# Gated convolution, windowed attention with sinks, and two SwiGLU feed-forward layers

A Trainium2 kernel in Tile, and a series of changes to it. Each change is traced through the code, then its result is given.

The kernel runs a gated convolution, a feed-forward layer, windowed attention and a second feed-forward layer over 512 tokens held as four row tiles. Most fp32 operands are split into a high and a low float32r part by a ScalarE copy and a subtraction on VectorE or GpSimd, and `mm3` sums three TensorE products in PSUM. Half of the convolution's output projection and most feed-forward products use a seven-product block scheme (chains X, Y and Z), many of whose summed weights are accumulated into HBM tiles by GpSimd DMAs that `sum_on` and `issue` start at labelled points. Weights arrive by DMA through `wraw`, split copies live in `wsp` and `big`, and the eight PSUM banks are shared by `ps_mm`, `ps_sc` and `ps_pt`. Blocks under `tc.manual_schedule` keep the written order on the compute engines, and the framework derives semaphores from reads and writes of tiles.

## The inputs

The reference program's inputs, by name, type and shape:

~~~text
x: float32 [1, 512, 1024]
a_pre_norm: float32 [1, 1024]
a_w_in: float32 [1, 1024, 3072]
a_conv_w: float32 [1, 3, 1024]
a_w_out: float32 [1, 1024, 1024]
a_post_norm: float32 [1, 1024]
ffn_pre_norm: float32 [2, 1024]
ffn_w_gate_up: float32 [2, 1024, 5632]
ffn_w_down: float32 [2, 2816, 1024]
ffn_post_norm: float32 [2, 1024]
kv_norm: float32 [1024]
w_kv: float32 [1024, 512]
b_pre_norm: float32 [1, 1024]
b_w_q: float32 [1, 1024, 1024]
b_sinks: float32 [1, 16]
b_w_o: float32 [1, 1024, 1024]
b_post_norm: float32 [1, 1024]
~~~

## The kernel

This version passes the check below. Parts that the changes do not touch are left out, as marked.

~~~python
from contextlib import ExitStack
import numpy as np
import concourse.bass as bass
import concourse.tile as tile
from concourse import mybir
from concourse._compat import with_exitstack
from concourse.masks import make_identity
F32 = mybir.dt.float32
F32R = mybir.dt.float32r
AF = mybir.ActivationFunctionType
ALU = mybir.AluOpType
PSUM = bass.MemoryType.PSUM
P = 128
D = 1024
S = 512
KT = D // P
F = 2816
NF = F // P
ROUNDS = [(0, 6), (6, 12), (12, 18), (18, 22)]
PLAIN = 2
ADDED = (1, 2, 3, 4, 5, 7)
BEGIN = {
    "c0": "g00", "c1": "g01", "c3": "g02", "c4": "d00", "c6": "g03", "o0": "g04", "o1": "d01",
    "0f1": "g05", "0p0": "g06", "0p1": "d02", "0p2": "g07", "0p3": "g08", "0p4": "g09",
    "a0": "g10", "a1": "g11", "a3": "g12", "a4": "d10", "a6": "g13", "a7": "g14", "a8": "d11",
    "1f0": "g15", "1f1": "g16", "1p0": "d12", "1p2": "g17", "1p3": "g18", "1p4": "g19",
}
CONV = (
    "c2 u2 b2 c3 u3 b3 c4 u4 b4 c5 u5 P1 P5 b5 P6 P3 c6 P7 P2 u6 P4 b6 w0 c7 u7 w1 b7 w2 w3"
)
LAST = (9, 7, 5, 3)
WARM = 9
LEAD = 2
LINE_LEAD = 3
EARLY_IN, REST_IN = 2, 0
ORDER = (
    "R- T0 g0 S0 O- T1 Q0 M0 Q1 Z0 P0 P1 S1 T2 L0 Q2 L1 G M1 E00 E01 T3 H- Q3 P2 P3 E10 E11 Z1 z0 K W0 L2 L3 A A A N0 W1 W2 N1 W3 g1 z1"
)
STEP = {
    "S": "scores", "M": "maxima", "E": "exponents", "N": "normalise", "T": "turn", "P": "high",
    "L": "low", "W": "weigh", "O": "out", "Q": "project", "R": "rotate", "H": "split",
    "G": "weights", "Z": "project", "z": "out",
}
N_SLOT, N_WIDE, N_RAW, N_W = 43, 14, 7, 4
EARLY = 4
HD = 64
NH = 16
NKV = 4
NB = 4
EPS = 1e-6
G_APRE, G_KV, G_BPRE = 0, 8, 16
G_FPRE = (24, 32)
G_CONV = 40
N_GAIN = 64
B_CONV, B_ATT, B_FFN = 0, 1, (2, 3)
# ... lines 56 to 76 left out
):
    nc = tc.nc
    E = mybir.EngineType
    ALL = {E.PE, E.DVE, E.Activation, E.Pool}
    const = ctx.enter_context(tc.tile_pool(name="const", bufs=1))
    big = ctx.enter_context(tc.tile_pool(name="big", bufs=N_SLOT))
    wides = ctx.enter_context(tc.tile_pool(name="wides", bufs=N_WIDE))
    wraw = ctx.enter_context(tc.tile_pool(name="wraw", bufs=N_RAW))
    wsp = ctx.enter_context(tc.tile_pool(name="wsp", bufs=N_W))
    small = ctx.enter_context(tc.tile_pool(name="small", bufs=3))
    hbm = ctx.enter_context(tc.tile_pool(name="hbm", bufs=1, space=bass.MemoryType.DRAM))
    ps_mm = ctx.enter_context(tc.tile_pool(name="ps_mm", bufs=4, space=PSUM))
    ps_sc = ctx.enter_context(tc.tile_pool(name="ps_sc", bufs=2, space=PSUM))
    ps_pt = ctx.enter_context(tc.tile_pool(name="ps_pt", bufs=2, space=PSUM))
    uid = [0]
    def name(s):
        uid[0] += 1
        return f"{s}_{uid[0]}"
    def slot(s, dt=F32, w=S):
        return big.tile([P, w], dt, tag="slot", name=name(s), padded_shape=[P, S])
    def wide(s, dt=F32):
        return wides.tile([P, D], dt, tag="wide", name=name(s))
    def halves(s, dt=F32):
        w = wide(s, dt)
        return w[:, :S], w[:, S:]
    turn = [0]
    def bank(s, pool=None):
        if pool is None:
            pool = (ps_mm, ps_sc, ps_mm, ps_pt)[turn[0] % 4]
            turn[0] += 1
        return pool.tile([P, S], F32, tag="bank", name=name(s))
    gt = const.tile([P, N_GAIN], F32, name="gt")
    ident = const.tile([P, P], F32, name="ident")
    make_identity(nc, ident)
    ones = const.tile([P, P], F32, name="ones")
    nc.vector.memset(ones, 1.0)
    ones_r = const.tile([P, P], F32R, name="ones_r")
    nc.vector.memset(ones_r.bitcast(F32), 1.0)
    mhalf = const.tile([P, 4], F32, name="mhalf")
    nc.vector.memset(mhalf, -0.5)
    mask = const.tile([P, 2 * P], F32, name="mask")
    snk = const.tile([P, NH], F32, name="snk")
    nsnk = const.tile([P, NH], F32, name="nsnk")
    hs = [None] * NB
    kept = [hbm.tile([P, D], F32, name=f"kept{t}") for t in range(NB)]
    def g(col, k):
        return gt[:, col + k : col + k + 1]
    def fetch(src, n=D):
        raw = wraw.tile([P, D], F32, tag="raw", name=name("raw"))
        dst = raw[:, :n]
        if len(src.shape) == 3:
            src, dst = src.rearrange("k p c -> p k c"), dst.rearrange("p (k c) -> p k c", c=S)
        nc.sync.dma_start(dst, src)
        return raw
    class Two:
        def __init__(self, s, dt):
            self.of = [slot(s, dt) for _ in range(2)]
        def __getitem__(self, at):
            h = at[1].start // S
            return self.of[h][:, at[1].start - h * S : at[1].stop - h * S]
    def split_weights(src, raw=None, slots=False):
# ... lines 138 to 147 left out
        hi = wsp.tile([P, D], F32R, tag="whi", name=name("whi"))
        lo = wsp.tile([P, D], F32R, tag="wlo", name=name("wlo"))
        nc.scalar.activation(hi, raw, AF.Copy)
        nc.vector.tensor_tensor(out=lo, in0=raw, in1=hi.bitcast(F32), op=ALU.subtract)
        return hi, lo
    def mm3(out, whi, wlo, xhi, xlo, start, stop, **kw):
        nc.tensor.matmul(out, whi, xlo, start=start, stop=False, **kw)
        nc.tensor.matmul(out, whi, xhi, start=False, stop=False, **kw)
        nc.tensor.matmul(out, wlo, xhi, start=False, stop=stop, **kw)
    def project(ps, w, x, c0=0, c1=S):
        whi, wlo = w
        for k in range(KT):
            kk = slice(k * P, (k + 1) * P)
            mm3(ps[:, c0:c1], whi[:, kk], wlo[:, kk], x[k][0][:, c0:c1], x[k][1][:, c0:c1],
                k == 0, k == KT - 1)
    def unit(ps, t, ws, x, ks, n, k0=0, c0=0, c1=S):
        tk = slice(t * P, (t + 1) * P)
        for k in ks:
            w = ws[k // 2]
            kk = slice((k % 2) * S + c0, (k % 2) * S + c1)
            mm3(ps, x[k0 + k][0][:, tk], x[k0 + k][1][:, tk], w[0][:, kk], w[1][:, kk],
                k == 0, k == n - 1)
    xt = [halves("xt") for _ in range(KT // 2)]
    xt = [xt[k // 2][k % 2] for k in range(KT)]
    first = [wraw.tile([P, D], F32, tag="raw", name=name("raw")) for _ in range(3)]
    def piece(queue, i, c0, c1):
        queue.dma_start(first[i][:, c0:c1], w_in[0, i, :, c0:c1])
    nc.scalar.dma_start(gt, gains)
    nc.sync.dma_start(xt[0], xT[0])
    piece(nc.sync, 0, 0, 384)
    piece(nc.scalar, 0, 384, 768)
    nc.sync.dma_start(xt[1], xT[1])
    nc.sync.dma_start(xt[2], xT[2])
    piece(nc.sync, 0, 768, D)
    piece(nc.sync, 1, 0, S)
    nc.sync.dma_start(xt[3], xT[3])
    piece(nc.sync, 1, S, D)
    nc.sync.dma_start(xt[4], xT[4])
    piece(nc.sync, 2, 0, S)
    nc.sync.dma_start(xt[5], xT[5])
    piece(nc.sync, 2, S, D)
    nc.sync.dma_start(xt[6], xT[6])
    nc.sync.dma_start(xt[7], xT[7])
    later = [fetch(w_in[1, t]) for t in range(min(3, N_RAW - 3))]
    class Update:
        def __init__(self, mix, gain, gpres):
            self.mix, self.gpres, self.gain = mix, gpres, gain
            self.s, self.v, self.r = (
                small.tile([P, n], F32, tag=tag, name=name(tag))
                for tag, n in (("us", 12), ("uv", 8), ("ur", 8))
            )
            self.x = [[None] * KT for _ in gpres]
            self.xn, self.banks, self.parts = {}, {}, {}
            self.leaves = False
        def load(self, queue=nc.sync):
            self.G, self.junk = wide("G"), wide("junk")
            queue.dma_start(self.G, behind[self.gain].partition_broadcast(P))
        def take(self, t, half, ps):
            m = self.mix[t][:, half * S : (half + 1) * S]
            nc.vector.tensor_tensor(out=m, in0=ps, in1=m, op=ALU.add)
        def square_mix(self, t, half):
            m = self.mix[t][:, half * S : (half + 1) * S]
            i = 2 * t + half
            nc.scalar.activation(self.junk[:, :S], m, AF.Square, scale=1 / 32,
                                 accum_out=self.s[:, i : i + 1])
# ... lines 213 to 234 left out
        def mean(self, t):
# ... lines 236 to 239 left out
            nc.gpsimd.tensor_tensor(out=self.r[:, t : t + 1], in0=self.v[:, t : t + 1],
                                    in1=mhalf[:, :1], op=ALU.pow)
        def update(self, t, c0=0, c1=D):
            c = slice(c0, c1)
            nc.vector.scalar_tensor_tensor(
                out=hs[t][:, c], in0=self.mix[t][:, c], scalar=self.r[:, t : t + 1],
                in1=hs[t][:, c], op0=ALU.mult, op1=ALU.add,
            )
            if self.leaves:
                nc.sync.dma_start(kept[t], hs[t])
        def square(self, t):
            nc.scalar.activation(self.junk, hs[t], AF.Square, scale=1 / 32,
                                 accum_out=self.s[:, 8 + t : 9 + t])
# ... lines 253 to 260 left out
        def norm(self, t):
            self.xn[t] = wide("xn")
            nc.scalar.activation(self.xn[t], hs[t], AF.Copy, scale=self.r[:, 4 + t : 5 + t])
# ... lines 264 to 273 left out
        def split(self, n, f, hf):
            if self.x[n][f] is None:
                self.x[n][f] = (slot("xhi", F32R), slot("xlo", F32R))
            hi, lo = self.x[n][f]
            c = slice(hf * 256, (hf + 1) * 256)
            src = self.banks[f % 4, hf][:, (f // 4) * 256 : (f // 4 + 1) * 256]
            nc.scalar.activation(hi[:, c], src, AF.Copy, scale=g(self.gpres[n], f))
            nc.vector.scalar_tensor_tensor(
                out=lo[:, c], in0=src, scalar=g(self.gpres[n], f), in1=hi[:, c].bitcast(F32),
                op0=ALU.mult, op1=ALU.subtract,
            )
        def keep(self, b, hf, vector=False):
            for i in range(2):
                if (i, hf, b // 2) not in self.parts:
# ... lines 288 to 296 left out
        def factors(self):
            x = self.x[0]
            made = {p: [] for p in range(1, 8)}
            for p, k0, c in ((1, 0, 0), (2, 4, 0), (3, 4, 256)):
                made[p] = [[a[:, c : c + 256] for a in x[k0 + k]] for k in range(4)]
            for j in range(2):
                q11, q21, q12, q22 = (self.parts[i, hf, j] for hf in range(2) for i in range(2))
                nc.vector.tensor_tensor(out=q11, in0=q11, in1=q12, op=ALU.subtract)
                nc.vector.tensor_tensor(out=q12, in0=q22, in1=q12, op=ALU.subtract)
                nc.vector.scalar_tensor_tensor(out=q22, in0=q22, scalar=-1.0, in1=q11,
                                               op0=ALU.mult, op1=ALU.subtract)
                nc.vector.scalar_tensor_tensor(out=q21, in0=q22, scalar=-1.0, in1=q21,
                                               op0=ALU.mult, op1=ALU.subtract)
                for p, q in ((6, q22), (5, q11), (7, q12), (4, q21)):
                    hi, lo = halves("xt", F32R)
                    nc.scalar.activation(hi, q, AF.Copy)
                    nc.vector.tensor_tensor(out=lo, in0=q, in1=hi.bitcast(F32),
                                            op=ALU.subtract)
                    made[p] += [[a[:, c : c + 256] for a in (hi, lo)] for c in (0, 256)]
            return made
    class Ahead:
        def __init__(self, srcs):
            self.srcs, self.raws, self.ready = list(srcs), [], []
            self.fetch(2)
        def fetch(self, n):
            for _ in range(n):
                if self.srcs:
                    self.raws.append(fetch(self.srcs.pop(0)))
        def slots(self):
            self.ready.append(split_weights(None, self.raws.pop(0), True))
            self.fetch(1)
        def hi(self):
            raw = self.raws.pop(0)
            hi = wsp.tile([P, D], F32R, tag="whi", name=name("whi"))
            lo = wsp.tile([P, D], F32R, tag="wlo", name=name("wlo"))
            nc.scalar.activation(hi, raw, AF.Copy)
            self.begun = raw, hi, lo
        def lo(self):
# ... lines 335 to 337 left out
            self.fetch(1)
        def one(self):
            self.hi()
            self.lo()
    class Raw:
        def __init__(self, *srcs):
            self.srcs = srcs
            self.widths = [s.shape[0] * S if len(s.shape) == 3 else D for s in srcs]
            self.n = sum(self.widths)
        def fetch(self):
            self.tile, c = wraw.tile([P, D], F32, tag="raw", name=name("raw")), 0
            for src, n in zip(self.srcs, self.widths):
                dst = self.tile[:, c : c + n]
                if len(src.shape) == 3:
                    src, dst = (src.rearrange("k p c -> p k c"),
                                dst.rearrange("p (k c) -> p k c", c=S))
                nc.sync.dma_start(dst, src)
                c += n
    class Job:
        alone = slots = False
        begun = None
        def __init__(self, raws, run, then=None, make=None):
            self.raws, self.run, self.then, self.make = raws, run, then, make
        def add(self):
            if self.make:
                raw = self.raws[0].tile
                nc.vector.tensor_tensor(out=raw, in0=raw, in1=self.raws[1].tile, op=ALU.add)
        def prepare(self):
# ... lines 366 to 372 left out
            hi = wsp.tile([P, D], F32R, tag="whi", name=name("whi"))
            lo = wsp.tile([P, D], F32R, tag="wlo", name=name("wlo"))
# ... lines 375 to 377 left out
            self.w = hi, lo
    def in_line(jobs, late, paced=True):
        raws = []
        for j, job in enumerate(jobs):
# ... lines 382 to 407 left out
    class Sums:
        def __init__(self, blocks, shape, every=True):
            self.blocks = blocks
            n = 4 if every else 2
            self.sums = [hbm.tile(shape, F32, name=name("hsum")) for _ in range(n)]
            a, b, c, d = blocks
            ab, ac, *rest = self.sums
            self.steps = [[(ab, a, None), (ac, a, None)], [(ab, b, ALU.add), (ac, c, ALU.add)]]
            if every:
                abc, abcd = rest
                self.steps[0] += [(abc, c, None), (abcd, d, None)]
                self.steps += [[(abc, ab, ALU.add)], [(abcd, abc, ALU.add)]]
        def step(self):
            issues.extend(self.steps.pop(0))
    issues = []
    def issue(n, behind=None):
        for dst, src, op in issues[:n]:
            if len(dst.shape) == 3:
                dst, src = (t.rearrange("k (a b) c -> (k a) (b c)", b=4) for t in (dst, src))
            else:
                dst, src = (t.rearrange("(a b) c -> a (b c)", b=2) for t in (dst, src))
            kw = {} if op is None else {"accum_op": op}
            made = tc.keep_in_program_order(
                nc.gpsimd.dma_start(dst, src, max_dma_last_dim=4 * 4 * S, **kw))
            if behind is not None:
                tc.add_manual_dep(
                    made.ins, behind.ins.name, mybir.DependencyInfo(
                        mybir.DependencyClass.Sync, mybir.DependencyReason.DATA),
                    reason="pace")
        del issues[:n]
# ... lines 438 to 446 left out
    summing = []
    def sum_on(at):
        issue(len(issues))
        if at in BEGIN:
            summing.append(sums_of[BEGIN[at]])
        for x in summing:
            x.step()
        summing[:] = [x for x in summing if x.steps]
    def pair_sums(gr, to):
        v = gr.rearrange("p (k r i c) -> p k r i c", k=2, r=2, i=2)
        a11, a21, a12, a22 = v[:, 0, :, 0], v[:, 0, :, 1], v[:, 1, :, 0], v[:, 1, :, 1]
# ... lines 458 to 463 left out
        to.append(t)
        def first():
            nc.scalar.activation(h, a11, AF.Copy)
            nc.vector.tensor_tensor(out=lo, in0=a11, in1=h.bitcast(F32), op=ALU.subtract)
        def add(p, q, u, v, w):
            nc.vector.tensor_tensor(out=p, in0=u, in1=v, op=ALU.subtract)
            nc.vector.scalar_tensor_tensor(out=q, in0=p if w is a11 else s2, scalar=-1.0,
                                           in1=w, op0=ALU.mult, op1=ALU.subtract)
        def split(src):
            hi, lo = slot("ahi", F32R), slot("alo", F32R)
            nc.scalar.activation(hi, src, AF.Copy)
            nc.vector.tensor_tensor(out=lo, in0=src, in1=hi.bitcast(F32), op=ALU.subtract)
            t.append((hi, lo))
        parts = [first, lambda: add(s1, s2, a22, a21, a11), lambda: add(s3, s4, a11, a21, a12)]
        return parts + [lambda src=src: split(src) for src in (*sums, gr[:, S:])]
    def left(t, p, r):
# ... lines 480 to 482 left out
        return [x[:, c * P : (c + 1) * P] for x in t[n]]
    def seven(acts, n, mix, first):
        banks, left_of = {}, {p: n for p in range(1, 8)}
        chain = {1: "X", 6: "X", 7: "X", 4: "X", 5: "Z", 3: "Z", 2: "Y"}
# ... lines 487 to 518 left out
    cols = small.tile([P, 4], F32, tag="cols", name=name("cols"))
    ws = [[wsp.tile([P, D], F32R, tag=tag, name=name(tag)) for tag in ("whi", "wlo")]
          for _ in range(3)]
    begun = [[bank("pcub", ps_mm if 3 * f + i < 4 else ps_sc) for i in range(3)]
             for f in range(2)]
    sums = small.tile([P, 4], F32, tag="sums", name=name("sums"))
    squares = wide("squares")
    def square(b):
        nc.scalar.activation(squares, hs[b], AF.Square, scale=1 / 32,
                             accum_out=sums[:, b : b + 1])
    with tc.manual_schedule(engines=ALL):
        warm = small.tile([P, 1], F32, tag="warm", name=name("warm"))
        nc.scalar.activation(warm, ones[:, 0:1], AF.Copy)
        idle = bank("idle", ps_pt)
        for _ in range(WARM):
            nc.tensor.matmul(idle[:, :P], ones, ones, start=True, stop=True)
        def first_hi(i, c0, c1):
            nc.scalar.activation(ws[i][0][:, c0:c1], first[i][:, c0:c1], AF.Copy)
        def first_lo(i, c0, c1):
            nc.vector.tensor_tensor(out=ws[i][1][:, c0:c1], in0=first[i][:, c0:c1],
                                    in1=ws[i][0][:, c0:c1].bitcast(F32), op=ALU.subtract)
        def token_hi(k):
            nc.scalar.activation(xs[k][0], xt[k], AF.Copy, scale=g(G_APRE, k))
        def token_lo(k):
            nc.vector.scalar_tensor_tensor(
                out=xs[k][1], in0=xt[k], scalar=g(G_APRE, k), in1=xs[k][0].bitcast(F32),
                op0=ALU.mult, op1=ALU.subtract,
            )
        FIRST = {0: [(0, 0, P), (0, P, 384)], 1: [(0, 384, 768)], 2: [(0, 768, D), (1, 0, S)],
                 4: [(1, S, D)], 5: [(2, 0, S)], 6: [(2, S, D)]}
        for k in range(KT):
            pieces = FIRST.get(k, [])
            token_hi(k)
            for p in pieces:
                first_hi(*p)
            for p in pieces:
                first_lo(*p)
            token_lo(k)
            for i in range(3):
                for t in range(3):
                    n = 3 * k + t
                    whi, wlo = (w[:, n % KT * P : (n % KT + 1) * P] for w in ws[n // KT])
                    nc.tensor.matmul(begun[0][t], (whi, wlo, whi)[i], xs[k][i == 2],
                                     start=k == i == 0, stop=k == KT - 1 and i == 2)
        later += [fetch(w_in[1, t]) for t in range(len(later), 3)]
        for b in range(NB):
            hs[b] = wide("h")
            nc.sync.dma_start(hs[b], x[b])
        nc.sync.dma_start(mask, tables[:, 2 * S :])
        nc.sync.dma_start(snk, sinks.partition_broadcast(P))
        ws = [split_weights(None, raw, True) for raw in later[:2]]
        square(0)
        square(1)
        ws.append(split_weights(None, later[2], True))
        square(2)
        square(3)
        project(begun[1][0], ws[0], xs)
        v = small.tile([P, 4], F32, tag="v", name=name("v"))
        nc.vector.tensor_scalar(out=v, in0=sums, scalar1=EPS, scalar2=None, op0=ALU.add)
# ... lines 578 to 594 left out
    def conv(f, pc=None, pu=None, pb=None):
# ... lines 596 to 599 left out
        if f < KT // 2:
            if f % 2 == 0:
                both.append(wide("yy"))
            y = both[-1][:, f % 2 * S : (f % 2 + 1) * S]
        def first(pc):
            nc.vector.tensor_tensor(out=cr, in0=pc, in1=rows, op=ALU.mult)
        def second(pu):
            nc.vector.tensor_tensor(out=ur, in0=pu, in1=rows, op=ALU.mult)
            eng.tensor_tensor(out=cu, in0=cr, in1=ur, op=ALU.mult)
# ... lines 609 to 619 left out
        def split():
            hi, lo = slot("yhi", F32R), slot("ylo", F32R)
            nc.scalar.activation(hi, y, AF.Copy)
            nc.vector.tensor_tensor(out=lo, in0=y, in1=hi.bitcast(F32), op=ALU.subtract)
            ys.append((hi, lo))
        def end():
            if f >= KT // 2:
                return [split, lambda: res.load(nc.scalar)] if f == KT - 2 else [split]
            if f % 2 == 0:
                return []
            p = pair_sums(both[-1], acts)
            return [lambda i=i: (p[i](), p[i + 1]()) for i in (0, 2, 4)]
        return first, second, taps, third, end
    def conv_jobs(f, pools):
        pss, steps_of = [], []
        def run(i):
            def products(job):
                if i == 0:
                    steps_of.extend(conv(f))
                pss.append(bank("pcub", pools[i]))
                project(pss[i], job.w, xs)
            return products
        def then(i):
            def steps():
                first, second, taps, third, end = steps_of
                if i < 2:
                    (first, second)[i](pss[i])
                    if i == 0:
                        return []
                    if f == KT - 1:
                        taps()
                        return []
                    return [taps]
                sum_on(f"c{f}")
                issue(len(issues))
                parts = [lambda: third(pss[2])] + end()
                if f == KT - 1:
                    for part in parts:
                        part()
                    return []
                return parts
            return steps
        return [Job([Raw(w_in[f, i])], run(i), then(i)) for i in range(3)]
    with tc.manual_schedule(engines=ALL):
# ... lines 664 to 685 left out
        for n in range(4):
            line[f"w{n}"] = closing = Job([Raw(w_out[n // 2, n % 2])], None)
            closing.slots = True
        in_line([line[n] for n in CONV.split()], late, False)
        ws = [line[f"w{n}"].w for n in range(4)]
    def tile_done(res, t, square=True):
        if t > 0:
            res.mean2(t - 1)
        res.scale(t, 0)
        res.mean(t)
        if t > 0:
            res.norm(t - 1)
        res.scale(t, 1)
        res.update(t)
        if square:
            res.square(t)
    def close(ws, x, k0, res, ahead, then=None, each=2):
        n = len(x) - k0
        def part(ps, t, half, ks):
            unit(ps, t, ws[len(ws) // 2 * half :], x, ks, n, k0)
        begun = [bank("pmix", ps_mm) for _ in range(2)]
        for half in range(2):
            part(begun[half], 0, half, range(n - 1))
            for _ in range(each if half == 0 or each > 1 else 0):
                ahead.one()
        for t in range(NB):
            for half in range(2):
                if t == 0:
                    ps = begun[half]
                    part(ps, t, half, range(n - 1, n))
                else:
                    ps = bank("pmix", ps_mm)
                    if (t, half) == (NB - 1, 1):
                        part(ps, t, half, range(2))
                        for b in range(4):
                            res.turn(b, (0, 1))
                        part(ps, t, half, range(2, n))
                        for f in range(4):
                            res.split(0, f, 0)
                        res.square_mix(t, 0)
                        res.square(NB - 2)
                        res.scale(t, 0)
                    else:
                        part(ps, t, half, range(n))
                res.take(t, half, ps)
                if (t, half) != (NB - 1, 0):
                    res.square_mix(t, half)
            if t < NB - 1:
                tile_done(res, t, square=t < NB - 2)
            if t == 0 and then:
                then()
    def last_tile(res, pieces, ahead=None):
        def some(i):
            for n, *f in pieces[i]:
                if n == "keep":
                    res.keep(f[0], 0, f[1])
                elif n == "weights":
                    ahead.slots()
                else:
                    res.split(n, f[0], 0)
        res.mean2(2)
        res.norm(2)
        res.mean(3)
        res.scale(3, 1)
        some(0)
        res.update(3)
        some(1)
        res.square(3)
        some(2)
        res.mean2(3)
        some(3)
        res.norm(3)
        some(4)
    def project_first(pss, ws, x, then):
        for hf in range(2):
            c = slice(hf * 256, (hf + 1) * 256)
            for ks in ((0, 1), *((k,) for k in range(2, KT))):
                for ps, (whi, wlo) in zip(pss, ws):
                    for k in ks:
                        kk = slice(k * P, (k + 1) * P)
                        mm3(ps[:, c], whi[:, kk], wlo[:, kk],
                            x[k][0][:, c], x[k][1][:, c], k == 0, k == KT - 1)
                for k in ks:
                    then(hf, k)
    def first_weights(l):
        return ([w_gu[l, f, j] for f in range(2) for j in range(2)]
                + [w_gb[l, 0, b] for b in range(2)])
    sum_on("o0")
    issue(len(issues))
    ahead = Ahead(first_weights(0))
    with tc.manual_schedule(engines=ALL):
        def sums_on():
            sum_on("o1")
            issue(len(issues))
        close(ws, ys, 0, res, ahead, sums_on)
    def ffn(l, before, ahead, gain, gpres, following):
        xs = before.x[0]
        pair = []
        def gate_pair(pg, pu):
            if not pair:
                pair.append(wide("gr"))
            j = len(pair) - 1
            pair.append(None)
            gr = pair[0][:, j * S : (j + 1) * S]
            nc.scalar.activation(gr, pg, AF.Silu)
            nc.vector.tensor_tensor(out=gr, in0=pu, in1=gr, op=ALU.mult)
            if j == 0:
                return
# ... lines 794 to 796 left out
        def gate_jobs(q, factors, out, to, then):
            sums = sums_of[f"g{l}{q}"]
            a21, a22, a11, a12 = (Raw(b) for b in sums.blocks)
            s1, s3, *rest = (Raw(b) for b in sums.sums)
            raws = {1: [a11], 2: [a12], 5: [s1], 7: [s3], 4: [a22]}
            if rest:
                raws[6], raws[3] = ([r] for r in rest)
            else:
                raws[6], raws[3] = [a11, s1], [a12, a11]
            chain = {1: "X", 6: "X", 7: "X", 4: "X", 5: "Z", 3: "Z", 2: "Y"}
            pools = {"X": ps_mm, "Y": ps_pt, "Z": ps_sc}
            split = {}
            if q == 0:
                pools = {"X": ps_sc, "Y": ps_pt, "Z": ps_mm}
                raws[1], raws[2] = [], []
                split = {1: ahead.ready[4], 2: ahead.ready[5]}
            banks, kept = {}, []
            def take(p):
                x, y, z = (banks.get(c) for c in "XYZ")
                st, u, gr = kept
                g0, g1 = (gr.rearrange("p (e h c) -> p e h c", e=2, h=2)[:, :, h]
                          for h in range(2))
                def tiles(a):
                    return a.rearrange("p (e c) -> p e c", e=2)
                if p in (1, 6):
                    nc.scalar.activation(st, x, AF.Copy)
                elif p == 2:
                    nc.vector.tensor_tensor(out=g0, in0=tiles(y), in1=tiles(st), op=ALU.add)
                elif p == 5:
                    nc.scalar.activation(u, z, AF.Copy)
                elif p == 7:
                    nc.vector.tensor_tensor(out=u, in0=x, in1=u, op=ALU.add)
                elif p == 3:
                    nc.vector.tensor_tensor(out=g1, in0=tiles(z), in1=tiles(st), op=ALU.add)
                else:
                    for g, m in ((g0, x), (g1, u)):
                        nc.vector.scalar_tensor_tensor(out=g, in0=tiles(m), scalar=-1.0, in1=g,
                                                       op0=ALU.mult, op1=ALU.mult)
            def run(p):
                def products(job):
                    if not kept:
                        kept.extend([slot("st"), slot("st"), wide("gr")])
                    whi, wlo = split[p] if p in split else job.w
                    c = chain[p]
                    opened = c not in banks
                    if opened:
                        banks[c] = bank("g" + c.lower(), pools[c])
                    for e in range(2):
                        for k in range(4):
                            kk = slice(e * S + k * P, e * S + (k + 1) * P)
                            mm3(banks[c][:, e * 256 : (e + 1) * 256], whi[:, kk], wlo[:, kk],
                                *factors[p][k], opened and e == k == 0,
                                e == 1 and k == 3 and p in (2, 3, 4), skip_group_check=True)
                    take(p)
                return products
            def gate():
                nc.scalar.activation(kept[2], kept[2], AF.Silu)
            def end():
                late = out(kept[2], to)
                then()
                return late
            return [Job(raws[p], run(p), {3: gate, 4: end}.get(p), len(raws[p]) > 1)
                    for p in (1, 2, 6, 5, 7, 3, 4)]
        def pair_acts(gr, to):
            for c in (0, S):
                hi, lo = slot("ahi", F32R), slot("alo", F32R)
                nc.scalar.activation(hi, gr[:, c : c + S], AF.Copy)
                nc.vector.tensor_tensor(out=lo, in0=gr[:, c : c + S], in1=hi.bitcast(F32),
                                        op=ALU.subtract)
                to.append((hi, lo))
        def down_jobs(kps, acts, first, sums, then):
            cs = [range(i, min(i + 2, len(kps))) for i in range(0, len(kps), 2)]
            b12, b11, b22, b21 = sums.blocks
# ... lines 870 to 878 left out
            def run(parts):
                def products(job):
                    at = 0
                    for p, c in parts:
                        product(p, cs[c], *(w[:, at : at + S * len(cs[c])] for w in job.w))
                        at += S * len(cs[c])
                return products
# ... lines 886 to 894 left out
        with tc.manual_schedule(engines=ALL):
            last_tile(before, [
                [(0, 4)], [(0, 5), ("keep", 0, False), ("weights",)],
                [], [("keep", 1, True), (0, 6), (0, 7), ("keep", 3, True)],
                [("keep", 2, False), ("weights",)]], ahead)
            def then(hf, k):
                if hf == 0 and k in (5, 6):
                    for b in ((0, 1), (2, 3))[k - 5]:
                        before.turn(b, (2,))
                if hf == 0 and k == 6:
                    for b in range(4):
                        before.turn(b, (3,))
                    for f in range(KT):
                        before.split(0, f, 1)
                    for b in range(4):
                        before.keep(b, 1)
                if hf == 1 and k == 1:
                    factors.update(before.factors())
                if hf == 1 and k == 3:
                    sum_on(f"{l}f0")
# ... lines 915 to 936 left out
            def weights(half, j):
                return w_dn[l, half : 4 - half : 3 - 2 * half, f0 // 2 + j]
# ... lines 939 to 1001 left out
    def rope(ps, eng):
        sh = slot("sh")
        nc.vector.stream_shuffle(sh, ps, swap)
        a = slot("ra")
        nc.vector.tensor_tensor(out=a, in0=ps, in1=ctab, op=ALU.mult)
        eng.tensor_tensor(out=sh, in0=sh, in1=stab, op=ALU.mult)
        eng.tensor_tensor(out=a, in0=a, in1=sh, op=ALU.add)
        return a
    def rope_split(a, eng):
        hi, lo = slot("rhi", F32R), slot("rlo", F32R)
        nc.scalar.activation(hi, a, AF.Copy)
        eng.tensor_tensor(out=lo, in0=a, in1=hi.bitcast(F32), op=ALU.subtract)
        return hi, lo
    class Queries:
        def __init__(self, t):
            self.t = t
            self.ps = None
        def weights(self):
            self.w = split_weights(w_q[self.t])
# ... lines 1021 to 1027 left out
        def rotate(self, eng=nc.gpsimd):
            self.rot = rope(self.ps, eng)
        def split(self, eng=nc.gpsimd):
            self.hi, self.lo = rope_split(self.rot, eng)
    class Heads:
        def __init__(self, t):
            self.t = t
            self.pss, self.pe, self.nm, self.sums, self.turned = {}, {}, {}, {}, {}
# ... lines 1036 to 1052 left out
        def maxima(self, half):
            pss = self.pss[half]
            nm = small.tile([P, 2, 2], F32, tag="nm", name=name("nm"))
# ... lines 1056 to 1066 left out
        def exponents(self, half, i):
            pe, nm = self.pe[half], self.nm[half]
            if i == 0:
                se = small.tile([P, 2, 2], F32, tag="se", name=name("se"))
                rs = small.tile([P, 2, 2], F32, tag="rs", name=name("rs"))
# ... lines 1072 to 1083 left out
        def normalise(self, half):
# ... lines 1085 to 1087 left out
            rd = small.tile([P, 2, 2], F32, tag="rd", name=name("rd"))
# ... lines 1089 to 1130 left out
        def out(self):
            hi, lo = slot("ohi", F32R), slot("olo", F32R)
            nc.scalar.activation(hi, self.po, AF.Copy)
            nc.vector.tensor_tensor(out=lo, in0=self.po, in1=hi.bitcast(F32), op=ALU.subtract)
            at.append((hi, lo))
    class Early:
        def __init__(self, u):
            self.half, self.t = u // NB, u % NB
# ... lines 1139 to 1141 left out
        def out(self):
            if self.half == 0:
                mix_o[self.t] = wide("mixo")
            nc.scalar.activation(mix_o[self.t][:, self.half * S : (self.half + 1) * S], self.ps,
                                 AF.Copy)
# ... lines 1147 to 1152 left out
    with tc.manual_schedule(engines=ALL):
# ... lines 1154 to 1196 left out
        for j in range(NB):
            nc.scalar.activation(dst[j][0], src[j], AF.Copy)
        for j in range(NB):
            nc.vector.tensor_tensor(out=dst[j][1], in0=src[j], in1=dst[j][0].bitcast(F32),
                                    op=ALU.subtract)
    with tc.manual_schedule(engines=ALL):
        sum_on("a0")
        for i in range(KT + 2):
            if i == KT:
                res = Update(mix_o, B_ATT, [G_FPRE[1]])
                res.leaves = True
                ahead = Ahead(first_weights(1))
            if i == KT + 1:
                res.load()
            for c in ORDER.split():
                if c == "A":
                    if i == KT:
                        ahead.one()
                    continue
                if c == "K":
                    if i == 2:
                        ks.append(rope_split(rope(pk[1], nc.gpsimd), nc.gpsimd))
                    continue
                late = c.endswith("-")
                op, n = c[0], [int(d) for d in c[1:].rstrip("-")]
                t = i - late
                if op == "g":
                    u = 2 * (t - EARLY - 1) + n[0]
                    if u in (-2, -1, 2, 3):
                        j = u + 2 if u < 0 else u
                        early_w.append(split_weights(w_o[j // 2, j % 2], slots=j >= EARLY_IN))
                    continue
                if op in "SMENTPLWO":
                    t -= op in "TPLWO"
                    of = hp
                elif op in "QRH":
                    t += LEAD
                    of = qs
                elif op == "G":
                    t += LEAD + 1
                    of = qs
                    if KT <= t < KT + 4:
                        j = t - KT
                        rest_w.append(split_weights(w_o[j // 2, 2 + j % 2], slots=j >= REST_IN))
                else:
                    t = 2 * (t - EARLY - 1) + n.pop(0)
                    of = early
                if 0 <= t < len(of) and not (op in "RH" and t < LEAD - 1):
                    getattr(of[t], STEP[op])(*n)
                if op in "RH" and i <= KT:
                    issue(len(issues) // 2 if op == "R" else len(issues))
            if i <= KT:
                sum_on(f"a{i + 1}")
        close(rest_w, at, EARLY, res, ahead, lambda: sum_on(f"a{KT + 2}"), 1)
    ffn(1, res, ahead, B_FFN[1], [], [])
def _lay_out(x, a_pre_norm, a_w_in, a_conv_w, a_w_out, a_post_norm, ffn_pre_norm,
             ffn_w_gate_up, ffn_w_down, ffn_post_norm, kv_norm, w_kv, b_pre_norm, b_w_q,
             b_sinks, b_w_o, b_post_norm):
    c = np.ascontiguousarray
    def cols(v):
        return np.asarray(v).reshape(KT, P).T
    def stationary(w, n):
        w = np.asarray(w)
        k = w.shape[0] // P
        return w.reshape(k, P, n, P).transpose(2, 1, 0, 3).reshape(n, P, k * P)
    heads = np.arange(NH).reshape(NKV // 2, 2, NH // NKV).transpose(0, 2, 1).ravel()
    wq = np.asarray(b_w_q[0]).reshape(D, NH, HD)[:, heads].reshape(D, NH * HD)
    wo = np.asarray(b_w_o[0]).reshape(NH, HD, D)[heads].reshape(NH * HD, D)
    def moving(w):
        w = np.asarray(w)
        return w.reshape(-1, 2, P, 2, S).transpose(3, 0, 2, 1, 4).reshape(2, -1, P, 2 * S)
    def blocks(w):
        w = np.asarray(w).reshape(-1, 2, P, 2, S).transpose(1, 3, 0, 2, 4)
        return np.stack([w[0, 0], w[0, 1], w[1, 1], w[1, 0]])
# ... lines 1271 to 1283 left out
        tables[b : b + half, S : 2 * S] = -np.sin(ang)
        tables[b + half : b + 2 * half, S : 2 * S] = np.sin(ang)
    qi, kj = np.arange(P)[:, None], np.arange(2 * P)[None, :]
    diff = P + qi - kj
    tables[:, 2 * S :] = np.where((diff >= 0) & (diff < P), 0.0, -1e30)
    wi = stationary(a_w_in[0], 3 * KT).reshape(3, KT, P, D)
    wi = c(wi[[1, 2, 0]].transpose(1, 0, 2, 3))
    wi[0] = wi[0].reshape(3, P, KT, P).transpose(2, 0, 1, 3).reshape(3, KT, P, P).transpose(
        0, 2, 1, 3).reshape(3, P, D)
    gu = np.stack([stationary(ffn_w_gate_up[l], 2 * NF).reshape(2, NF, P, D) for l in range(2)])
    gu = gu.transpose(0, 2, 1, 3, 4)
    gb = gu[:, PLAIN:].reshape(2, -1, 2, 2, P, 2, S).transpose(0, 1, 3, 5, 4, 2, 6)
    gb = gb.reshape(2, -1, 4, P, D)
    kv = np.asarray(w_kv)
    return {
        "xT": c(np.asarray(x)[0].T.reshape(KT, P, S)),
        "x": c(np.asarray(x)[0].reshape(NB, P, D)),
        "gains": c(gains),
        "behind": c(behind),
        "sinks": c(np.asarray(b_sinks)[0][heads]),
        "tables": tables,
        "w_in": wi,
        "w_ob": c(blocks(np.asarray(a_w_out[0])[: D // 2])),
        "w_out": c(moving(np.asarray(a_w_out[0])[D // 2 :])),
        "w_gu": c(gu[:, :PLAIN]),
        "w_gb": c(gb),
        "w_dn": c(np.stack([blocks(ffn_w_down[l]) for l in range(2)])),
        "w_k": c(stationary(kv[:, :256], 2)),
        "w_v": c(kv[:, 256:].reshape(KT, P, 256).transpose(1, 0, 2).reshape(P, KT * 256)),
        "w_q": c(stationary(wq, KT)),
        "w_o": c(moving(wo)),
    }
def kernel(**inputs):
# ... lines 1317 to 1320 left out
    for n, a in _lay_out(**inputs).items():
        arrays[f"in_{n}_dram"] = a
        args.append(nc.dram_tensor(f"in_{n}_dram", a.shape, mybir.dt.from_np(a.dtype),
                                   kind="ExternalInput").ap())
    args.append(nc.dram_tensor("out_0_dram", (NB, P, D), F32, kind="ExternalOutput").ap())
# ... lines 1326 to 1330 left out
~~~

## The check

Each version is built for the chip and then run in the instruction-level simulator with its race detector on. The run must end, and the outputs must be finite and agree with the reference within bounds. A version can fail by a data race (a PSUM bank conflict among them), a semaphore race, a deadlock, NaN or inf, wrong values, a read of memory that it has not written, or a refusal by the build. The simulator fills memory that was never written with NaN and refuses most reads of bytes that still belong to an earlier tile. Tile gives a tile its slot at its first write; tiles of one tag take their slots in the order in which the code first writes them, while other ready work may be reordered; a deadlock over slots is found when the kernel is built.

## Change 1, to the kernel above

This one passes the check and is taken as given; a later change starts from it.

~~~diff
--- before.py
+++ after.py
@@ -16,14 +16,14 @@
 KT = D // P
 F = 2816
 NF = F // P
-ROUNDS = [(0, 6), (6, 12), (12, 18), (18, 22)]
+ROUNDS = [(0, 6), (6, 10), (10, 14), (14, 18), (18, 22)]
 PLAIN = 2
 ADDED = (1, 2, 3, 4, 5, 7)
 BEGIN = {
     "c0": "g00", "c1": "g01", "c3": "g02", "c4": "d00", "c6": "g03", "o0": "g04", "o1": "d01",
-    "0f1": "g05", "0p0": "g06", "0p1": "d02", "0p2": "g07", "0p3": "g08", "0p4": "g09",
+    "0f1": "g05", "0p0": "g06", "0p1": "d02", "0p2": "g07", "0p3": "g08", "0s1": "g09", "0p5": "d03",
     "a0": "g10", "a1": "g11", "a3": "g12", "a4": "d10", "a6": "g13", "a7": "g14", "a8": "d11",
-    "1f0": "g15", "1f1": "g16", "1p0": "d12", "1p2": "g17", "1p3": "g18", "1p4": "g19",
+    "1f0": "g15", "1f1": "g16", "1p0": "d12", "1p2": "g17", "1p3": "g18", "1s1": "g19", "1p5": "d13",
 }
 CONV = (
     "c2 u2 b2 c3 u3 b3 c4 u4 b4 c5 u5 P1 P5 b5 P6 P3 c6 P7 P2 u6 P4 b6 w0 c7 u7 w1 b7 w2 w3"
@@ -34,7 +34,7 @@
 LINE_LEAD = 3
 EARLY_IN, REST_IN = 2, 0
 ORDER = (
-    "R- T0 g0 S0 O- T1 Q0 M0 Q1 Z0 P0 P1 S1 T2 L0 Q2 L1 G M1 E00 E01 T3 H- Q3 P2 P3 E10 E11 Z1 z0 K W0 L2 L3 A A A N0 W1 W2 N1 W3 g1 z1"
+    "R- T0 g0 S0 O- T1 Q0 M0 Q1 Z0 P0 P1 S1 T2 L0 Q2 L1 G M1 E00 E01 T3 H- Q3 P2 P3 E10 E11 Z1 z0 K W0 L2 L3 N0 W1 W2 N1 W3 g1 z1"
 )
 STEP = {
     "S": "scores", "M": "maxima", "E": "exponents", "N": "normalise", "T": "turn", "P": "high",
@@ -699,15 +699,15 @@
         res.update(t)
         if square:
             res.square(t)
-    def close(ws, x, k0, res, ahead, then=None, each=2):
+    def close(ws, x, k0, res, ahead, then=None):
         n = len(x) - k0
         def part(ps, t, half, ks):
             unit(ps, t, ws[len(ws) // 2 * half :], x, ks, n, k0)
         begun = [bank("pmix", ps_mm) for _ in range(2)]
         for half in range(2):
             part(begun[half], 0, half, range(n - 1))
-            for _ in range(each if half == 0 or each > 1 else 0):
-                ahead.one()
+            ahead.one()
+            ahead.one()
         for t in range(NB):
             for half in range(2):
                 if t == 0:
@@ -811,26 +811,24 @@
                 raws[1], raws[2] = [], []
                 split = {1: ahead.ready[4], 2: ahead.ready[5]}
             banks, kept = {}, []
-            def take(p):
-                x, y, z = (banks.get(c) for c in "XYZ")
-                st, u, gr = kept
-                g0, g1 = (gr.rearrange("p (e h c) -> p e h c", e=2, h=2)[:, :, h]
-                          for h in range(2))
-                def tiles(a):
-                    return a.rearrange("p (e c) -> p e c", e=2)
+            def take(p, e):
+                x, y, z = (banks[c][e][:, :256] if c in banks else None for c in "XYZ")
+                gr = kept[2]
+                g0, g1 = (gr[:, c : c + 256] for c in (e * S, e * S + 256))
+                s, u = kept[e][:, :256], kept[e][:, 256:]
                 if p in (1, 6):
-                    nc.scalar.activation(st, x, AF.Copy)
+                    nc.scalar.activation(s, x, AF.Copy)
                 elif p == 2:
-                    nc.vector.tensor_tensor(out=g0, in0=tiles(y), in1=tiles(st), op=ALU.add)
+                    nc.vector.tensor_tensor(out=g0, in0=y, in1=s, op=ALU.add)
                 elif p == 5:
                     nc.scalar.activation(u, z, AF.Copy)
                 elif p == 7:
                     nc.vector.tensor_tensor(out=u, in0=x, in1=u, op=ALU.add)
                 elif p == 3:
-                    nc.vector.tensor_tensor(out=g1, in0=tiles(z), in1=tiles(st), op=ALU.add)
+                    nc.vector.tensor_tensor(out=g1, in0=z, in1=s, op=ALU.add)
                 else:
                     for g, m in ((g0, x), (g1, u)):
-                        nc.vector.scalar_tensor_tensor(out=g, in0=tiles(m), scalar=-1.0, in1=g,
+                        nc.vector.scalar_tensor_tensor(out=g, in0=m, scalar=-1.0, in1=g,
                                                        op0=ALU.mult, op1=ALU.mult)
             def run(p):
                 def products(job):
@@ -840,17 +838,19 @@
                     c = chain[p]
                     opened = c not in banks
                     if opened:
-                        banks[c] = bank("g" + c.lower(), pools[c])
+                        banks[c] = [bank("g" + c.lower(), pools[c]) for _ in range(2)]
                     for e in range(2):
                         for k in range(4):
                             kk = slice(e * S + k * P, e * S + (k + 1) * P)
-                            mm3(banks[c][:, e * 256 : (e + 1) * 256], whi[:, kk], wlo[:, kk],
-                                *factors[p][k], opened and e == k == 0,
-                                e == 1 and k == 3 and p in (2, 3, 4), skip_group_check=True)
-                    take(p)
+                            mm3(banks[c][e][:, :256], whi[:, kk], wlo[:, kk], *factors[p][k],
+                                opened and k == 0, k == 3 and p in (2, 3, 4),
+                                skip_group_check=True)
+                        take(p, e)
                 return products
             def gate():
-                nc.scalar.activation(kept[2], kept[2], AF.Silu)
+                for e in range(2):
+                    both = kept[2][:, e * S : (e + 1) * S]
+                    nc.scalar.activation(both, both, AF.Silu)
             def end():
                 late = out(kept[2], to)
                 then()
@@ -1202,17 +1202,7 @@
     with tc.manual_schedule(engines=ALL):
         sum_on("a0")
         for i in range(KT + 2):
-            if i == KT:
-                res = Update(mix_o, B_ATT, [G_FPRE[1]])
-                res.leaves = True
-                ahead = Ahead(first_weights(1))
-            if i == KT + 1:
-                res.load()
             for c in ORDER.split():
-                if c == "A":
-                    if i == KT:
-                        ahead.one()
-                    continue
                 if c == "K":
                     if i == 2:
                         ks.append(rope_split(rope(pk[1], nc.gpsimd), nc.gpsimd))
@@ -1243,11 +1233,14 @@
                     of = early
                 if 0 <= t < len(of) and not (op in "RH" and t < LEAD - 1):
                     getattr(of[t], STEP[op])(*n)
-                if op in "RH" and i <= KT:
+                if op in "RH":
                     issue(len(issues) // 2 if op == "R" else len(issues))
-            if i <= KT:
-                sum_on(f"a{i + 1}")
-        close(rest_w, at, EARLY, res, ahead, lambda: sum_on(f"a{KT + 2}"), 1)
+            sum_on(f"a{i + 1}")
+        res = Update(mix_o, B_ATT, [G_FPRE[1]])
+        res.leaves = True
+        res.load()
+        ahead = Ahead(first_weights(1))
+        close(rest_w, at, EARLY, res, ahead)
     ffn(1, res, ahead, B_FFN[1], [], [])
 def _lay_out(x, a_pre_norm, a_w_in, a_conv_w, a_w_out, a_post_norm, ffn_pre_norm,
              ffn_w_gate_up, ffn_w_down, ffn_post_norm, kv_norm, w_kv, b_pre_norm, b_w_q,
~~~

## Change 2, to the kernel above

~~~diff
--- before.py
+++ after.py
@@ -16,7 +16,7 @@
 KT = D // P
 F = 2816
 NF = F // P
-ROUNDS = [(0, 6), (6, 12), (12, 18), (18, 22)]
+ROUNDS = [(0, 6), (6, 10), (10, 14), (14, 18), (18, 22)]
 PLAIN = 2
 ADDED = (1, 2, 3, 4, 5, 7)
 BEGIN = {
@@ -308,11 +308,14 @@
                 nc.vector.scalar_tensor_tensor(out=q21, in0=q22, scalar=-1.0, in1=q21,
                                                op0=ALU.mult, op1=ALU.subtract)
                 for p, q in ((6, q22), (5, q11), (7, q12), (4, q21)):
-                    hi, lo = halves("xt", F32R)
+                    two = wide("xt", F32R)
+                    hi, lo = two[:, :S], two[:, S:]
+                    two = two.rearrange("p (i c) -> p i c", i=2)
                     nc.scalar.activation(hi, q, AF.Copy)
                     nc.vector.tensor_tensor(out=lo, in0=q, in1=hi.bitcast(F32),
                                             op=ALU.subtract)
-                    made[p] += [[a[:, c : c + 256] for a in (hi, lo)] for c in (0, 256)]
+                    made[p] += [[hi[:, c : c + 256], lo[:, c : c + 256], two[:, :, c : c + 256]]
+                                for c in (0, 256)]
             return made
     class Ahead:
         def __init__(self, srcs):
@@ -811,25 +814,34 @@
                 raws[1], raws[2] = [], []
                 split = {1: ahead.ready[4], 2: ahead.ready[5]}
             banks, kept = {}, []
+            def tiles(a):
+                return a.rearrange("p (e c) -> p e c", e=2)
             def take(p):
                 x, y, z = (banks.get(c) for c in "XYZ")
                 st, u, gr = kept
                 g0, g1 = (gr.rearrange("p (e h c) -> p e h c", e=2, h=2)[:, :, h]
                           for h in range(2))
-                def tiles(a):
-                    return a.rearrange("p (e c) -> p e c", e=2)
-                if p in (1, 6):
-                    nc.scalar.activation(st, x, AF.Copy)
-                elif p == 2:
-                    nc.vector.tensor_tensor(out=g0, in0=tiles(y), in1=tiles(st), op=ALU.add)
+                def add(out, a, b):
+                    nc.vector.tensor_tensor(out=out, in0=a, in1=b, op=ALU.add)
+                if p == 2:
+                    add(g0, tiles(y), tiles(st))
                 elif p == 5:
                     nc.scalar.activation(u, z, AF.Copy)
-                elif p == 7:
-                    nc.vector.tensor_tensor(out=u, in0=x, in1=u, op=ALU.add)
                 elif p == 3:
-                    nc.vector.tensor_tensor(out=g1, in0=tiles(z), in1=tiles(st), op=ALU.add)
+                    add(g1, tiles(z), tiles(st))
                 else:
-                    for g, m in ((g0, x), (g1, u)):
+                    for e in range(2):
+                        a, b = x[e][:, :256], x[e][:, 256:]
+                        ste, ue = (v[:, e * 256 : (e + 1) * 256] for v in (st, u))
+                        if p == 7:
+                            add(ue, a, ue)
+                            add(ue, b, ue)
+                            continue
+                        nc.scalar.activation(ste, a, AF.Copy)
+                        if p != 1:
+                            add(ste, b, ste)
+                if p == 4:
+                    for g, m in ((g0, st), (g1, u)):
                         nc.vector.scalar_tensor_tensor(out=g, in0=tiles(m), scalar=-1.0, in1=g,
                                                        op0=ALU.mult, op1=ALU.mult)
             def run(p):
@@ -840,13 +852,24 @@
                     c = chain[p]
                     opened = c not in banks
                     if opened:
-                        banks[c] = bank("g" + c.lower(), pools[c])
+                        banks[c] = ([bank("gx", pools[c]) for _ in range(2)] if c == "X"
+                                    else bank("g" + c.lower(), pools[c]))
                     for e in range(2):
                         for k in range(4):
                             kk = slice(e * S + k * P, e * S + (k + 1) * P)
-                            mm3(banks[c][:, e * 256 : (e + 1) * 256], whi[:, kk], wlo[:, kk],
-                                *factors[p][k], opened and e == k == 0,
-                                e == 1 and k == 3 and p in (2, 3, 4), skip_group_check=True)
+                            xhi, xlo, *xboth = factors[p][k]
+                            kw = {"skip_group_check": True}
+                            if c == "X" and xboth:
+                                nc.tensor.matmul(banks[c][e], whi[:, kk], xboth[0], start=False,
+                                                 stop=False, **kw)
+                                nc.tensor.matmul(banks[c][e][:, :256], wlo[:, kk], xhi,
+                                                 start=False, stop=k == 3 and p == 4, **kw)
+                                continue
+                            out = (banks[c][e][:, :256] if c == "X"
+                                   else banks[c][:, e * 256 : (e + 1) * 256])
+                            mm3(out, whi[:, kk], wlo[:, kk], xhi, xlo,
+                                opened and k == 0 and (c == "X" or e == 0),
+                                e == 1 and k == 3 and p in (2, 3), **kw)
                     take(p)
                 return products
             def gate():
~~~

The change moves to five rounds and runs chain X as a joint high-and-low product into two full banks, whose halves `take` adds. Two things are to be checked: whether BEGIN starts every sum that the five ROUNDS make the down jobs read, and whether columns 256 to 511 of each X bank start from cleared written-bits when first written with `start=False`.

The HBM tiles that `Sums` names `hsum` are filled only by the DMAs that `step()` puts into `issues`. `step()` runs on members of `summing`, and a sum joins that list only under `if at in BEGIN`. BEGIN is untouched and names three down sums per layer, `d00` to `d02` and `d10` to `d12`. The new ROUNDS cut the eleven tile pairs into 3, 2, 2, 2 and 2. The closing round slices `w_dn` itself through `weights`, so four rounds per layer reach `down_jobs` with a `sums` of their own. The fourth, `(14, 18)`, has no start. Its tiles are never a destination, no write exists for the load to wait on, and `nc.sync.dma_start(dst, src)` fetches NaN. Layer 1 has the same hole, met later.

Product 1 has two-entry factors, so `mm3` writes `banks[c][e][:, :256]` with start set at `k == 0`. The Trainium skill's page "PSUM — Partial Sum Buffer" says this clears the written-bits of the whole bank. Product 6 therefore overwrites columns 256 to 511 first and adds afterwards, so the X banks are sound.

Verdict: it produces NaN or inf.

Result: the version produced NaN or inf.

~~~text
NonfiniteError: hsum_51_172 has 131072 nan elements, 100%
~~~

## Change 3, on top of change 1

~~~diff
--- before.py
+++ after.py
@@ -29,7 +29,7 @@
     "c2 u2 b2 c3 u3 b3 c4 u4 b4 c5 u5 P1 P5 b5 P6 P3 c6 P7 P2 u6 P4 b6 w0 c7 u7 w1 b7 w2 w3"
 )
 LAST = (9, 7, 5, 3)
-WARM = 9
+WARM = 10
 LEAD = 2
 LINE_LEAD = 3
 EARLY_IN, REST_IN = 2, 0
@@ -170,24 +170,24 @@
     xt = [halves("xt") for _ in range(KT // 2)]
     xt = [xt[k // 2][k % 2] for k in range(KT)]
     first = [wraw.tile([P, D], F32, tag="raw", name=name("raw")) for _ in range(3)]
-    def piece(queue, i, c0, c1):
-        queue.dma_start(first[i][:, c0:c1], w_in[0, i, :, c0:c1])
+    CUTS = [(0, 2), (2, 4), (4, KT)]
+    def piece(queue, t, c):
+        c = slice(CUTS[c][0] * P, CUTS[c][1] * P)
+        queue.dma_start(first[t][:, c], w_in[0, t, :, c])
     nc.scalar.dma_start(gt, gains)
     nc.sync.dma_start(xt[0], xT[0])
-    piece(nc.sync, 0, 0, 384)
-    piece(nc.scalar, 0, 384, 768)
+    piece(nc.scalar, 0, 0)
+    piece(nc.sync, 2, 0)
+    piece(nc.scalar, 1, 0)
     nc.sync.dma_start(xt[1], xT[1])
+    for t in range(3):
+        piece(nc.sync, t, 1)
     nc.sync.dma_start(xt[2], xT[2])
-    piece(nc.sync, 0, 768, D)
-    piece(nc.sync, 1, 0, S)
     nc.sync.dma_start(xt[3], xT[3])
-    piece(nc.sync, 1, S, D)
-    nc.sync.dma_start(xt[4], xT[4])
-    piece(nc.sync, 2, 0, S)
-    nc.sync.dma_start(xt[5], xT[5])
-    piece(nc.sync, 2, S, D)
-    nc.sync.dma_start(xt[6], xT[6])
-    nc.sync.dma_start(xt[7], xT[7])
+    for t in range(3):
+        piece(nc.sync, t, 2)
+    for k in range(4, KT):
+        nc.sync.dma_start(xt[k], xT[k])
     later = [fetch(w_in[1, t]) for t in range(min(3, N_RAW - 3))]
     class Update:
         def __init__(self, mix, gain, gpres):
@@ -544,22 +544,34 @@
                 out=xs[k][1], in0=xt[k], scalar=g(G_APRE, k), in1=xs[k][0].bitcast(F32),
                 op0=ALU.mult, op1=ALU.subtract,
             )
-        FIRST = {0: [(0, 0, P), (0, P, 384)], 1: [(0, 384, 768)], 2: [(0, 768, D), (1, 0, S)],
-                 4: [(1, S, D)], 5: [(2, 0, S)], 6: [(2, S, D)]}
-        for k in range(KT):
-            pieces = FIRST.get(k, [])
+        def products(k, passes):
+            kk = slice(k * P, (k + 1) * P)
+            for i, t in passes:
+                whi, wlo = ws[t]
+                nc.tensor.matmul(begun[0][t], (whi, whi, wlo)[i][:, kk],
+                                 xs[k][i == 1], start=k == i == 0,
+                                 stop=k == KT - 1 and i == 2)
+        token_hi(0)
+        for t in range(3):
+            first_hi(t, 0, 1)
+        first_lo(0, 0, 1)
+        first_lo(1, 0, 1)
+        token_lo(0)
+        first_lo(2, 0, 1)
+        for t in range(3):
+            first_hi(t, 1, 2)
+        products(0, [(0, 0), (0, 1), (0, 2), (2, 0), (2, 1), (1, 0), (1, 1), (1, 2), (2, 2)])
+        for k in range(1, KT):
             token_hi(k)
-            for p in pieces:
-                first_hi(*p)
-            for p in pieces:
-                first_lo(*p)
             token_lo(k)
-            for i in range(3):
-                for t in range(3):
-                    n = 3 * k + t
-                    whi, wlo = (w[:, n % KT * P : (n % KT + 1) * P] for w in ws[n // KT])
-                    nc.tensor.matmul(begun[0][t], (whi, wlo, whi)[i], xs[k][i == 2],
-                                     start=k == i == 0, stop=k == KT - 1 and i == 2)
+            for k0, k1 in CUTS:
+                if k == max(k0 - 1, 1):
+                    for t in range(3):
+                        if k0:
+                            first_hi(t, k0, k1)
+                    for t in range(3):
+                        first_lo(t, max(k0, 1), k1)
+            products(k, [(i, t) for i in range(3) for t in range(3)])
         later += [fetch(w_in[1, t]) for t in range(len(later), 3)]
         for b in range(NB):
             hs[b] = wide("h")
@@ -699,7 +711,7 @@
         res.update(t)
         if square:
             res.square(t)
-    def close(ws, x, k0, res, ahead, then=None):
+    def close(ws, x, k0, res, ahead):
         n = len(x) - k0
         def part(ps, t, half, ks):
             unit(ps, t, ws[len(ws) // 2 * half :], x, ks, n, k0)
@@ -732,8 +744,6 @@
                     res.square_mix(t, half)
             if t < NB - 1:
                 tile_done(res, t, square=t < NB - 2)
-            if t == 0 and then:
-                then()
     def last_tile(res, pieces, ahead=None):
         def some(i):
             for n, *f in pieces[i]:
@@ -774,10 +784,9 @@
     issue(len(issues))
     ahead = Ahead(first_weights(0))
     with tc.manual_schedule(engines=ALL):
-        def sums_on():
-            sum_on("o1")
-            issue(len(issues))
-        close(ws, ys, 0, res, ahead, sums_on)
+        sum_on("o1")
+        issue(len(issues))
+        close(ws, ys, 0, res, ahead)
     def ffn(l, before, ahead, gain, gpres, following):
         xs = before.x[0]
         pair = []
@@ -1280,9 +1289,6 @@
     diff = P + qi - kj
     tables[:, 2 * S :] = np.where((diff >= 0) & (diff < P), 0.0, -1e30)
     wi = stationary(a_w_in[0], 3 * KT).reshape(3, KT, P, D)
-    wi = c(wi[[1, 2, 0]].transpose(1, 0, 2, 3))
-    wi[0] = wi[0].reshape(3, P, KT, P).transpose(2, 0, 1, 3).reshape(3, KT, P, P).transpose(
-        0, 2, 1, 3).reshape(3, P, D)
     gu = np.stack([stationary(ffn_w_gate_up[l], 2 * NF).reshape(2, NF, P, D) for l in range(2)])
     gu = gu.transpose(0, 2, 1, 3, 4)
     gb = gu[:, PLAIN:].reshape(2, -1, 2, 2, P, 2, S).transpose(0, 1, 3, 5, 4, 2, 6)
@@ -1295,7 +1301,7 @@
         "behind": c(behind),
         "sinks": c(np.asarray(b_sinks)[0][heads]),
         "tables": tables,
-        "w_in": wi,
+        "w_in": c(wi[[1, 2, 0]].transpose(1, 0, 2, 3)),
         "w_ob": c(blocks(np.asarray(a_w_out[0])[: D // 2])),
         "w_out": c(moving(np.asarray(a_w_out[0])[D // 2 :])),
         "w_gu": c(gu[:, :PLAIN]),
~~~

The change loads the first weights in plain layout by CUTS, reorders the opening splits and products, and calls `sum_on("o1")` before `close`. Two things are to be checked: whether `first_hi` and `first_lo`, with the bounds now passed, write every column of `ws` that `products` reads, and whether block `k` of `w_in[0, t]` in the new layout is the one that `xs[k]` must meet.

`first_hi` keeps its body, `ws[i][0][:, c0:c1]`, so its bounds count columns. The new calls pass block numbers. `first_hi(t, 0, 1)` and `first_hi(t, 1, 2)` write columns 0 and 1 of each high tile, and the loop adds columns 2 and 3 at k = 1 and 4 to 7 at k = 3. `products` slices with `kk = slice(k * P, (k + 1) * P)`. Its first matmul, pass `(0, 0)` for k = 0, takes columns 0 to 127 of `ws[0][0]`, and 126 of them have not been written by then. `piece` does scale CUTS by `P`, but it fills `first`, not `ws`. The read of unwritten `whi` bytes comes at the first weight product. `first_lo` leaves the same gap in `wlo`, which pass 2 reads only afterwards.

`stationary` ends in `.transpose(2, 1, 0, 3).reshape(n, P, k * P)`, so column block k of a tile holds weight rows k·128 to k·128+127, the features of `xT[k]`. With the second permutation of `wi[0]` removed, block k of `w_in[0, t]` is the one `xs[k]` must meet, so the layout is correct.

Verdict: it reads memory that it has not written, or goes out of bounds.

Result: the version read memory that it had not written, or went out of bounds.

~~~text
RuntimeError: Attempt to read data for sbuf tensor whi_117_240 (id: 42) accessed memory that's partially uninitialized
~~~

## Change 4, to the kernel above

~~~diff
--- before.py
+++ after.py
@@ -16,14 +16,14 @@
 KT = D // P
 F = 2816
 NF = F // P
-ROUNDS = [(0, 6), (6, 12), (12, 18), (18, 22)]
+ROUNDS = [(0, 6), (6, 10), (10, 14), (14, 18), (18, 22)]
 PLAIN = 2
 ADDED = (1, 2, 3, 4, 5, 7)
 BEGIN = {
     "c0": "g00", "c1": "g01", "c3": "g02", "c4": "d00", "c6": "g03", "o0": "g04", "o1": "d01",
-    "0f1": "g05", "0p0": "g06", "0p1": "d02", "0p2": "g07", "0p3": "g08", "0p4": "g09",
+    "0f1": "g05", "0p0": "g06", "0p1": "d02", "0p2": "g07", "0p3": "g08", "0s1": "g09", "0p5": "d03",
     "a0": "g10", "a1": "g11", "a3": "g12", "a4": "d10", "a6": "g13", "a7": "g14", "a8": "d11",
-    "1f0": "g15", "1f1": "g16", "1p0": "d12", "1p2": "g17", "1p3": "g18", "1p4": "g19",
+    "1f0": "g15", "1f1": "g16", "1p0": "d12", "1p2": "g17", "1p3": "g18", "1s1": "g19", "1p5": "d13",
 }
 CONV = (
     "c2 u2 b2 c3 u3 b3 c4 u4 b4 c5 u5 P1 P5 b5 P6 P3 c6 P7 P2 u6 P4 b6 w0 c7 u7 w1 b7 w2 w3"
@@ -308,7 +308,9 @@
                 nc.vector.scalar_tensor_tensor(out=q21, in0=q22, scalar=-1.0, in1=q21,
                                                op0=ALU.mult, op1=ALU.subtract)
                 for p, q in ((6, q22), (5, q11), (7, q12), (4, q21)):
-                    hi, lo = halves("xt", F32R)
+                    two = wide("xt", F32R)
+                    hi, lo = two[:, :S], two[:, S:]
+                    two = two.rearrange("p (i c) -> p i c", i=2)
                     nc.scalar.activation(hi, q, AF.Copy)
                     nc.vector.tensor_tensor(out=lo, in0=q, in1=hi.bitcast(F32),
                                             op=ALU.subtract)
@@ -811,25 +813,34 @@
                 raws[1], raws[2] = [], []
                 split = {1: ahead.ready[4], 2: ahead.ready[5]}
             banks, kept = {}, []
+            def tiles(a):
+                return a.rearrange("p (e c) -> p e c", e=2)
             def take(p):
                 x, y, z = (banks.get(c) for c in "XYZ")
                 st, u, gr = kept
                 g0, g1 = (gr.rearrange("p (e h c) -> p e h c", e=2, h=2)[:, :, h]
                           for h in range(2))
-                def tiles(a):
-                    return a.rearrange("p (e c) -> p e c", e=2)
-                if p in (1, 6):
-                    nc.scalar.activation(st, x, AF.Copy)
-                elif p == 2:
-                    nc.vector.tensor_tensor(out=g0, in0=tiles(y), in1=tiles(st), op=ALU.add)
+                def add(out, a, b):
+                    nc.vector.tensor_tensor(out=out, in0=a, in1=b, op=ALU.add)
+                if p == 2:
+                    add(g0, tiles(y), tiles(st))
                 elif p == 5:
                     nc.scalar.activation(u, z, AF.Copy)
-                elif p == 7:
-                    nc.vector.tensor_tensor(out=u, in0=x, in1=u, op=ALU.add)
                 elif p == 3:
-                    nc.vector.tensor_tensor(out=g1, in0=tiles(z), in1=tiles(st), op=ALU.add)
+                    add(g1, tiles(z), tiles(st))
                 else:
-                    for g, m in ((g0, x), (g1, u)):
+                    for e in range(2):
+                        a, b = x[e][:, :256], x[e][:, 256:]
+                        ste, ue = (v[:, e * 256 : (e + 1) * 256] for v in (st, u))
+                        if p == 7:
+                            add(ue, a, ue)
+                            add(ue, b, ue)
+                            continue
+                        nc.scalar.activation(ste, a, AF.Copy)
+                        if p != 1:
+                            add(ste, b, ste)
+                if p == 4:
+                    for g, m in ((g0, st), (g1, u)):
                         nc.vector.scalar_tensor_tensor(out=g, in0=tiles(m), scalar=-1.0, in1=g,
                                                        op0=ALU.mult, op1=ALU.mult)
             def run(p):
@@ -840,13 +851,25 @@
                     c = chain[p]
                     opened = c not in banks
                     if opened:
-                        banks[c] = bank("g" + c.lower(), pools[c])
-                    for e in range(2):
-                        for k in range(4):
-                            kk = slice(e * S + k * P, e * S + (k + 1) * P)
-                            mm3(banks[c][:, e * 256 : (e + 1) * 256], whi[:, kk], wlo[:, kk],
-                                *factors[p][k], opened and e == k == 0,
-                                e == 1 and k == 3 and p in (2, 3, 4), skip_group_check=True)
+                        banks[c] = ([bank("gx", pools[c]) for _ in range(2)] if c == "X"
+                                    else bank("g" + c.lower(), pools[c]))
+                    steps = [(e, k, slice(e * S + k * P, e * S + (k + 1) * P))
+                             for e in range(2) for k in range(4)]
+                    kw = {"skip_group_check": True}
+                    if c == "X" and len(factors[p][0]) == 3:
+                        for e, k, kk in steps:
+                            nc.tensor.matmul(banks[c][e], whi[:, kk], factors[p][k][2],
+                                             start=opened and k == 0, stop=False, **kw)
+                        for e, k, kk in steps:
+                            nc.tensor.matmul(banks[c][e][:, :256], wlo[:, kk], factors[p][k][0],
+                                             start=False, stop=k == 3 and p == 4, **kw)
+                    else:
+                        for e, k, kk in steps:
+                            out = (banks[c][e][:, :256] if c == "X"
+                                   else banks[c][:, e * 256 : (e + 1) * 256])
+                            mm3(out, whi[:, kk], wlo[:, kk], *factors[p][k][:2],
+                                opened and k == 0 and (c == "X" or e == 0),
+                                e == 1 and k == 3 and p in (2, 3), **kw)
                     take(p)
                 return products
             def gate():
~~~

The change moves to five rounds with new BEGIN labels and gives chain X two banks, with a joint high-and-low product chosen by the length of `factors[p][0]`. Two things are to be checked: whether the entries `factors` builds select a path that writes columns 256 to 511 of the X banks before `take` reads them, and whether `sum_on` starts `d03` and `d13` before their fetch.

`factors` now builds `two`, but the line that fills the lists is still `made[p] += [[a[:, c : c + 256] for a in (hi, lo)] for c in (0, 256)]`, and products 1 to 3 take pairs from `x`. Every entry has length 2, so `len(factors[p][0]) == 3` is false for all seven products. The else path sends chain X to `banks[c][e][:, :256]` only. After product 1, `take` reads just `a`. After product 6 it runs `add(ste, b, ste)` with `b = x[e][:, 256:]`, columns that no instruction wrote for this `gx` tile.

For `q == 0` chain X takes both `ps_sc` slots, which earlier full-width tiles such as the `pcub` banks have used, so those bytes still belong to an earlier tile. A chip would be harmed too: the Trainium skill's page "PSUM — Partial Sum Buffer" says a start clears bits and leaves unwritten data readable, so `st` would gain stale values.

BEGIN lists `d03` under `"0p5"` and `d13` under `"1p5"`. They serve the round `(14, 18)`, while the gate jobs of `q == 0` fall in round `(0, 6)`, so the X read is met first.

Verdict: it reads memory that it has not written, or goes out of bounds.

Result: the version read memory that it had not written, or went out of bounds.

~~~text
RuntimeError: Attempt to read data for psum tensor gx_426_2023 (id: 53) accessed memory that's potentially conflicting with
  - xt_394_1793 (line 107, id: 50)
~~~
